# A change to a kernel

A Trainium2 kernel in Tile. Each change is traced through the code before it is run; then its result is given, and at the end why.

## The inputs

From the reference program:

~~~python
D_MODEL = 1024
BATCH = 1
SEQ = 256
DEPTH = 1
HEAD_DIM = 64
N_HEADS = 4
BRANCH_W = N_HEADS * HEAD_DIM
N_BRANCH = 4
Q_BLOCK = 128
CMP_BLOCK = 32
SEL_BLOCK = 64
SEL_TOPK = 16
NSA_WINDOW = 512
SWA_WINDOW = 128
SWA_KV_HEADS = 2
RET_CHUNK = 128
RMS_EPS = 1e-6
LN_EPS = 1e-5
NEG_INF = -1e30
TINY = 1e-30
FORCED_SCORE = 1e4
IN_WIDTHS = (
    BRANCH_W, 6 * HEAD_DIM, 3 * N_HEADS, BRANCH_W,
    BRANCH_W, SWA_KV_HEADS * HEAD_DIM, SWA_KV_HEADS * HEAD_DIM, BRANCH_W,
    BRANCH_W, BRANCH_W, BRANCH_W, BRANCH_W,
    BRANCH_W, BRANCH_W, BRANCH_W, BRANCH_W,
)
IN_W = sum(IN_WIDTHS)
IN_OFFSETS = tuple(int(v) for v in np.cumsum(IN_WIDTHS)[:-1])
DEPTH_2 = 2
N_A_LAYERS = DEPTH_2 // 2
N_B_LAYERS = DEPTH_2 - N_A_LAYERS
CONV_WIDTH = 31
DIFF_HEADS = 8
DIFF_HEAD_DIM = 64
DIFF_V_DIM = 2 * DIFF_HEAD_DIM
ROT_DIM = DIFF_HEAD_DIM // 4
ROPE_THETA = 500000.0
MEM_TOKENS = 256
MEM_HEADS = 4
MEM_HEAD_DIM = D_MODEL // MEM_HEADS
SUBLN_EPS = 1e-5
def setup_inputs(seed=0):
    out = dict(first_inputs(seed))
    for name, value in second_inputs(seed + 1).items():
        if name != "x":
            out[name + "_2"] = value
    return out
def setup_inputs(seed=0):
    import zlib
    import numpy as np
    out = dict(_drawn_inputs(seed))
    spreads = {}
    factors = {'b_ada': 3.063,
     'norm_g': 3.098,
     'cmp_pos': 8.0,
     'sink': 8.0,
     'norm_mix_2': 3.468,
     'norm_mem_2': 8.0,
     'norm_ffn_2': 3.117,
     'norm_final_2': 2.963,
     'conv_b_pw1_2': 5.93,
     'conv_ln_g_2': 2.907,
     'conv_ln_b_2': 5.5,
     'conv_b_pw2_2': 3.209,
     'kv_norm_2': 4.857,
     'diff_lambda_k1_2': 4.685,
     'diff_lambda_k2_2': 5.248,
     'diff_subln_g_2': 6.195}
    for name, (base, spread) in spreads.items():
        noise = np.random.default_rng([zlib.crc32(name.encode()), seed]).standard_normal(out[name].shape)
        drawn = base * np.exp(spread * noise) if base else spread * noise
        out[name] = jnp.asarray(drawn.astype(out[name].dtype))
    for name, factor in factors.items():
        out[name] = (out[name] * factor).astype(out[name].dtype)
    return out
~~~

## The kernel

This version passes the check below. Parts that the changes do not touch are left out, as marked.

~~~python
import math
from contextlib import ExitStack
import numpy as np
import concourse.bass as bass
import concourse.tile as tile
from concourse import mybir
F32 = mybir.dt.float32
F32R = mybir.dt.float32r
I32 = mybir.dt.int32
AF = mybir.ActivationFunctionType
ALU = mybir.AluOpType
AX = mybir.AxisListType
PSUM = bass.MemoryType.PSUM
P = 128
D = 1024
S = 256
HID = 2816
UW = 2048
TINY = 1e-30
NEG = -8e30
LAMBDA_INIT = 0.8 - 0.6 * math.exp(-0.3)
A_Q, A_KV, A_G, A_Z = 0, 256, 640, 652
B_Q, B_K, B_V, B_Z = 908, 1164, 1292, 1420
C_Q, C_K, C_V, C_Z = 1676, 1932, 2188, 2444
D_Q, D_K, D_V, D_Z = 2700, 2956, 3212, 3468
def _cols(*spans):
    return np.concatenate([np.arange(a, a + n) for a, n in spans])
# ... lines 28 to 42 left out
_START = "mm" + "am" * 12 + "mm"
def _units():
    u = []
    def fm(key, mat, n, cols=None):
        for j in range(0, n, 256):
            u.append((f"{key}{j // 256}", mat, cols, 0, 8, j, min(256, n - j)))
    def tm(key, mat, n, cols=None, nw=512):
        for j in range(0, n, nw):
            for k in range(2):
                u.append((f"{key}{j // nw}k{k}", mat, cols, 4 * k, 4, j, min(nw, n - j)))
# ... lines 53 to 64 left out
    todo = [(i, n) for i in range(4) for n in range(2)]
# ... lines 66 to 76 left out
    def mem_ffn(i):
        tm(f"mq{i}_", f"mem_w_q{i}", D)
        tm(f"mo{i}_", f"mem_w_o{i}", D)
        for j in range(HID // 256):
            u.append((f"fg{i}_{j}", f"ffn_w_gate{i}", None, 0, 8, 256 * j, 256))
            u.append((f"fu{i}_{j}", f"ffn_w_up{i}", None, 0, 8, 256 * j, 256))
            u.append((f"fd{i}_{j}", f"ffn_w_down{i}", None, 2 * j, 2, 0, D))
# ... lines 84 to 90 left out
UNITS = _units()
UIDX = {u[0]: i for i, u in enumerate(UNITS)}
_COLS = [("c", 8), ("b_ada", 24), ("norm_g", 8), ("b_pw1", 16), ("b_dw", 8), ("w_dw", 256),
# ... lines 94 to 96 left out
COFF, NCOL = {}, 0
# ... lines 98 to 100 left out
_ROWS = ["final_g", "norm_final", "b_pw2", "small"]
ROFF = {n: i for i, n in enumerate(_ROWS)}
_TABS = [("ident", 128), ("cau", 256), ("strict", 128), ("cmpb", 64), ("cmpm", 16), ("invf", 8), ("eye32", 32)]
TOFF, NTAB = {}, 0
# ... lines 105 to 107 left out
def _tables():
# ... lines 109 to 124 left out
    tab["eye32"] = 0.5 * np.tile(np.eye(32), (4, 1))
# ... lines 126 to 134 left out
def _fm(v):
    return np.asarray(v).reshape(-1, P).T
# ... lines 137 to 148 left out
    for i, (_, m, cols, k0, kc, n0, nw) in enumerate(UNITS):
# ... lines 150 to 180 left out
    tabs, bias, dec = _tables()
# ... lines 182 to 184 left out
def body(ctx, tc, a, out, dbg=None):
    nc = tc.nc
    dbg = dbg or {}
    V, A, T, SY = nc.vector, nc.scalar, nc.tensor, nc.sync
    cp = ctx.enter_context(tc.tile_pool(name="cp", bufs=1))
    ring = ctx.enter_context(tc.tile_pool(name="ring", bufs=1))
    acts = ctx.enter_context(tc.tile_pool(name="acts", bufs=1))
    sm = ctx.enter_context(tc.tile_pool(name="sm", bufs=3))
    pm = ctx.enter_context(tc.tile_pool(name="pm", bufs=4, space=PSUM))
    pa = ctx.enter_context(tc.tile_pool(name="pa", bufs=4, space=PSUM))
    dr = ctx.enter_context(tc.tile_pool(name="dr", bufs=1, space=bass.MemoryType.DRAM))
    uid = [0]
    def nm(s):
        uid[0] += 1
        return f"{s}_{uid[0]}"
    def tl(pool, tag, w, bufs=1, dt=F32):
        return pool.tile([P, w], dt, tag=tag, name=nm(tag), bufs=bufs)
    def smt(tag, w):
        return sm.tile([P, w], F32, tag=tag, name=nm(tag), bufs=3)
    def mmp():
        return pm.tile([P, 512], F32, tag="mm", name=nm("mm"))
    def atp():
        return pa.tile([P, 512], F32, tag="at", name=nm("at"))
    def dump(name, ap):
        if name in dbg:
            SY.dma_start(dbg[name], ap)
    tabs = cp.tile([P, NTAB], F32, name="tabs")
    cols = cp.tile([P, NCOL], F32, name="cols")
    srow = cp.tile([P, 320], F32, name="srow")
    x = cp.tile([P, 2, D], F32, name="x")
    def tab(n):
        return tabs[:, TOFF[n]:TOFF[n] + dict(_TABS)[n]]
    def col(n, i=0, w=1):
        return cols[:, COFF[n] + i:COFF[n] + i + w]
    ident = tab("ident")
    def bcrow(n):
        t = tl(sm, "bc", D, 2)
        SY.dma_start(t, a["rows"][ROFF[n]:ROFF[n] + 1, :].to_broadcast([P, D]))
        return t
    def raw_unit(key):
        i = UIDX[key]
        kc, nw = UNITS[i][4], UNITS[i][6]
        t = tl(ring, "raw", UW, 3)
        SY.dma_start(t[:, :kc * nw], a["w"][i, :, :kc * nw])
        return t, kc, nw
    def split_into(hi, lo, src):
        A.copy(hi, src)
        V.tensor_tensor(lo, src, hi.bitcast(F32), ALU.subtract)
    def unit(key):
        t, kc, nw = raw_unit(key)
        r = []
        step = D if kc == 8 or kc * nw == D else kc * nw // 2
        for s in range(0, kc * nw, step):
            hi, lo = tl(ring, "whi", D, 5, F32R), tl(ring, "wlo", D, 5, F32R)
            split_into(hi[:, :step], lo[:, :step], t[:, s:s + step])
            r.append(tuple(z[:, :step].rearrange("p (k n) -> p k n", n=P if kc == 8 else nw) for z in (hi, lo)))
        return r
    def fmv(t):
        return t.rearrange("p (b k t) -> p b k t", b=2, k=8)
    def new_act():
        return fmv(tl(acts, "act", UW, 4, F32R)), fmv(tl(acts, "act", UW, 4, F32R))
    def to_fm(o, act, w):
        (xh, xl), (wh, wl) = act, w
        for k in range(8):
            for i, (w_, x_) in enumerate(((wh, xh), (wh, xl), (wl, xh))):
                T.matmul(o, w_[:, k, :], x_[:, :, k, :], start=k == 0 and i == 0, stop=k == 7 and i == 2)
    def to_tm(o, act, b, ws, nsl=slice(None)):
        xh, xl = act
        tot = sum(w[0].shape[1] for w in ws)
        k = 0
        for wh, wl in ws:
            for kk in range(wh.shape[1]):
                for i, (x_, w_) in enumerate(((xh, wh), (xl, wh), (xh, wl))):
                    T.matmul(o, x_[:, b, k, :], w_[:, kk, nsl], start=k == 0 and i == 0, stop=k == tot - 1 and i == 2)
                k += 1
    def tm_phase(key, act, fin, nb=2):
        for n in range(nb):
            ws = unit(f"{key}{n}k0") + unit(f"{key}{n}k1")
            nw = ws[0][0].shape[2]
            for b in range(2):
                p = mmp()
                to_tm(p[:, :nw], act, b, ws)
                fin(b, n, p)
    MAGIC = 0x5F3759DF - (1 << 22) - (1 << 31)
    def rsqrt(hv, n):
        y = smt(f"rsy{n}", n)
        t = smt(f"rst{n}", n)
        V.tensor_scalar(t.bitcast(I32), hv.bitcast(I32), 1, None, ALU.logical_shift_right)
        V.tensor_scalar(y.bitcast(I32), t.bitcast(I32), -1, MAGIC, ALU.mult, ALU.add)
        for _ in range(3):
            V.tensor_tensor(t, y, y, ALU.mult)
            V.tensor_tensor(t, t, hv, ALU.mult)
            y2 = smt(f"rsy{n}", n)
            V.scalar_tensor_tensor(y2, t, 1.5, y, ALU.subtract, ALU.mult)
            y = y2
        return y
    def transposes(srcs):
        p = atp()
        for c, s in enumerate(srcs):
            T.transpose(p[:, c * P:(c + 1) * P], s, ident)
        return p[:, :len(srcs) * P]
    def k_t(p):
        return p.rearrange("p (k t) -> p k t", t=P)
    def chunks(src, c0, n=4):
        return [src[:, (c0 + c) * P:(c0 + c + 1) * P] for c in range(n)]
    def tm_to_act(act, b, src):
        for c0 in (0, 4):
            p = k_t(transposes(chunks(src, c0)))
            split_into(act[0][:, b, c0:c0 + 4, :], act[1][:, b, c0:c0 + 4, :], p)
    def x_acts(*gains):
        r = [new_act() for _ in gains]
        for n in range(2):
            for b in range(2):
                p = k_t(transposes(chunks(x[:, b, :], 4 * n)))
                for act, g in zip(r, gains):
                    f = tl(sm, "xs", 512, 3)
                    V.tensor_tensor(k_t(f), p, g[:, 4 * n:4 * n + 4, None].to_broadcast([P, 4, P]), ALU.mult)
                    split_into(act[0][:, b, 4 * n:4 * n + 4, :], act[1][:, b, 4 * n:4 * n + 4, :], k_t(f))
        return r
    def x_stat(b, eps=1e-6):
        ss, hv = smt("ss", 2), smt("hv", 1)
        for n in range(2):
            A.activation(tl(sm, "junk", 512, 1), x[:, b, n * 512:n * 512 + 512], AF.Square, accum_out=ss[:, n:n + 1])
        V.tensor_tensor(hv, ss[:, 0:1], ss[:, 1:2], ALU.add)
        V.tensor_scalar(hv, hv, 0.5 / D, 0.5 * eps, ALU.mult, ALU.add)
        return rsqrt(hv, 1)
    def over_partitions(r):
        t = tl(sm, "rbc", 256, 2)
        A.copy(t, transposes([z.to_broadcast([P, P]) for z in r]))
        return t
    def transposed(pool, pieces, bufs=3):
        r = []
        for s in range(0, len(pieces), 4):
            part = pieces[s:s + 4]
            p = transposes(part)
            t = tl(pool, "pt", 512, bufs)
            (A.copy if (s // 4) % 2 == 0 else V.tensor_copy)(t[:, :P * len(part)], p)
            r += chunks(t, 0, len(part))
        return r
    def fin_half(b, n, p, scale=0.5):
        nsl = slice(n * 512, n * 512 + 512)
        V.scalar_tensor_tensor(x[:, b, nsl], p, scale, x[:, b, nsl], ALU.mult, ALU.add)
    def fin_add(b, n, p):
        nsl = slice(n * 512, n * 512 + 512)
        V.tensor_tensor(x[:, b, nsl], p, x[:, b, nsl], ALU.add)
    FMAX = -3.0e38
    kvd = [[dr.tile([P, UW], F32, name=f"kvd{i}{j}") for j in range(2)] for i in range(2)]
    rope = cp.tile([P, 2, 2, 8], F32, name="rope")
    lam = cp.tile([P, 1], F32, name="lam")
    subg = cp.tile([P, 1], F32, name="subg")
    gq = cp.tile([P, 8], F32, name="gq")
    with tc.tile_pool(name="p0", bufs=1) as p0:
# ... lines 337 to 380 left out
        csil = p0.tile([P, 8, 32], F32, name="csil")
        V.tensor_copy(csil, ct[:, :, None].to_broadcast([P, 8, 32]))
        mod = cp.tile([P, 24], F32, name="mod")
# ... lines 384 to 412 left out
        gs = cp.tile([P, 8], F32, name="gs")
        V.scalar_tensor_tensor(gs, mod[:, 8:16], 1.0, col("norm_g", 0, 8), ALU.add, ALU.mult)
        hact = new_act()
# ... lines 416 to 424 left out
        posi = cp.tile([P, 2], I32, name="posi")
        SY.dma_start(posi, a["posn"])
        posf = cp.tile([P, 2], F32, name="posf")
# ... lines 428 to 431 left out
        BIGC = float(1.5 * 2 ** 23)
# ... lines 433 to 445 left out
        r1, r2 = smt("turns", 16), smt("turns", 16)
# ... lines 447 to 462 left out
    with tc.tile_pool(name="p1", bufs=1) as p1:
# ... lines 464 to 468 left out
        vt = p1.tile([P, 2, 512], F32, name="vt")
        dvt = p1.tile([P, 2, 268], F32, name="dvt")
        def fm_unit(key):
            p = mmp()
            for j, w in enumerate(unit(key + "0")):
                to_fm(p[:, j * 256:j * 256 + 256], hact, w)
            return p
# ... lines 476 to 498 left out
        cs = p1.tile([P, 4, 32], F32, name="cs")
# ... lines 500 to 505 left out
        kc = p1.tile([P, 8], F32, name="kc")
# ... lines 507 to 509 left out
        vcbd = p1.tile([P, 256], F32, name="vcbd")
# ... lines 511 to 518 left out
        def fin_z(i):
            def fin(b, n, p):
                z = p1.tile([P, 512], F32, name=nm("z"))
                zt = tl(p1, "t2", 512, 5)
                A.activation(zt, p, AF.Tanh, scale=0.5)
                V.scalar_tensor_tensor(z, zt, 1.0, p, ALU.add, ALU.mult)
                sz[i][b], sz[i + 1][b] = z[:, :256], z[:, 256:]
            return fin
        tm_phase("zab", hact, fin_z(0), 1)
        tm_phase("zcd", hact, fin_z(2), 1)
        tg = p1.tile([P, 2, 12], F32, name="tg")
        A.activation(tg, dvt[:, :, 256:268], AF.Tanh, scale=0.5)
        yh, yl = (tl(acts, "act", UW, 4, F32R).rearrange("p (i b k t) -> p i b k t", i=4, b=2, k=2) for _ in range(2))
        def finish_branch(i, b, o, sc):
            y = tl(p1, "y", 256, 2)
            V.scalar_tensor_tensor(y, o, sc, sz[i][b], ALU.mult, ALU.mult)
            dump(f"y{i}{b}", y)
            split_into(yh[:, i, b], yl[:, i, b], k_t(transposes(chunks(y, 0, 2))))
        def t2():
            return tl(p1, "t2", 512, 5)
        def half(i):
            return slice(64 * i, 64 * i + 64)
# ... lines 541 to 594 left out
        def scores(qn, kn, b, half_of, chunk_of, kchunk_of):
            nk = P * (b + 1)
            ps, n, r = [atp(), atp()], [0, 0], []
            for h in range(4):
                hf = half_of(h)
                o = ps[hf][:, n[hf] * 256:n[hf] * 256 + nk]
                n[hf] += 1
                T.matmul(o, qk[qn][half(hf), chunk_of(h), b * P:b * P + P], qk[kn][half(hf), kchunk_of(h), :nk])
                r.append(o)
            return r
        def weigh(b, av, col_of):
            todo = [(h, kb) for h in range(4) for kb in range(b + 1)]
            pts = transposed(p1, [av[h][:, kb * P:(kb + 1) * P] for h, kb in todo])
            o = atp()
            for (h, kb), pt in zip(todo, pts):
                c = col_of(h)
                T.matmul(o[:, half(h)], pt, vt[:, kb, c:c + 64], start=kb == 0, stop=kb == b)
            return o[:, :256]
        def h_d(t):
            return t.rearrange("p (h d) -> p h d", d=64)
        def swa(b):
# ... lines 616 to 698 left out
        swab = swat.rearrange("p (h k) -> p h k", h=4)
        def fm_pair(key, n0, c0, n1=None, c1=None):
            p = fm_unit(key)
            for n, c, j, cpy in ((n0, c0, 0, A.copy), (n1, c1, 1, V.tensor_copy)):
                if n:
                    if n not in qk:
                        qk[n] = f2()
                    cpy(qk[n][:, c, :], p[:, 256 * j:256 * j + 256])
# ... lines 707 to 717 left out
        mgd = tl(p1, "mgd", UW).rearrange("p (b n) -> p b n", b=2)
        tms = {}
        def merge_gate(i, n):
            ws = unit(f"mg{i}_{n}k0") + unit(f"mg{i}_{n}k1")
            tv = tms[i, n] = tl(p1, "tm", D, 3).rearrange("p (b n) -> p b n", b=2)
            for b in range(2):
                p = mmp()
                to_tm(p, hact, b, ws)
                A.activation(tv[:, b], p, AF.Tanh, scale=0.5)
        def project(i, n):
            w = unit(f"br{i}_{n}")
            nsl = slice(n * 512, n * 512 + 512)
            tv = tms.pop((i, n))
            for b in range(2):
                p = mmp()
                to_tm(p, (yh[:, i], yl[:, i]), b, w)
                if i == 0:
                    V.scalar_tensor_tensor(mgd[:, b, nsl], tv[:, b], 1.0, p, ALU.add, ALU.mult)
                else:
                    t = t2()
                    V.scalar_tensor_tensor(t, tv[:, b], 1.0, p, ALU.add, ALU.mult)
                    V.tensor_tensor(mgd[:, b, nsl], mgd[:, b, nsl], t, ALU.add)
        todo = [(i, n) for i in range(4) for n in range(2)]
        for k, (i, n) in enumerate(todo):
            merge_gate(i, n)
            if k > 1:
                project(*todo[k - 2])
        project(*todo[6])
        project(*todo[7])
        dump("mgd", mgd)
        gact = new_act()
        for b in range(2):
            tm_to_act(gact, b, mgd[:, b, :])
        gateb = tl(p1, "tm", D, 3)
        for c0 in (0, 4):
            A.copy(gateb[:, c0 * P:(c0 + 4) * P], transposes([gq[:, c0 + c:c0 + c + 1].to_broadcast([P, P]) for c in range(4)]))
        def fin_out(b, n, p):
            nsl = slice(n * 512, n * 512 + 512)
            t = t2()
            V.tensor_tensor(t, p, gateb[:, nsl], ALU.mult)
            V.tensor_tensor(x[:, b, nsl], x[:, b, nsl], t, ALU.add)
        tm_phase("wo", gact, fin_out)
    fgm = smt("fgm", 8)
    V.tensor_tensor(fgm, col("final_g", 0, 8), col("norm_mix0", 0, 8), ALU.mult)
    hact, = x_acts(fgm)
    fg, bp = bcrow("final_g"), bcrow("b_pw2")
    rr = []
    for b in range(2):
        r1 = x_stat(b)
        V.scalar_tensor_tensor(x[:, b, :], x[:, b, :], r1, fg, ALU.mult, ALU.mult)
        dump("x1", x)
        r = smt("r12", 1)
        V.tensor_tensor(r, r1, x_stat(b), ALU.mult)
        rr.append(r)
    rbc = over_partitions(rr)
    for b in range(2):
        V.tensor_tensor(x[:, b, :], x[:, b, :], bp, ALU.add)
    with tc.tile_pool(name="p2", bufs=1) as p2:
        bgh = p2.tile([P, 8], F32, name="bgh")
        V.tensor_scalar(bgh, col("b_pw1", 8, 8), 0.5, None, ALU.mult)
        u = p2.tile([P, 8, 288], F32, name="u")
        V.memset(u[:, :, 0:30], 0.0)
        V.memset(u[:, :, 286:288], 0.0)
        cacc = p2.tile([P, 8, 256], F32, name="cacc")
        eye32 = tab("eye32")[:, None, :].to_broadcast([P, 32, 32])
        for j in range(4):
# ... lines 784 to 796 left out
            rep = p2.tile([P, 4, 2, 284], F32, tag="rep", name=nm("rep"), bufs=2)
# ... lines 798 to 805 left out
            for jj in range(2):
                c = 2 * j + jj
                wd = p2.tile([P, 8, 4, 32], F32, tag="wd", name=nm("wd"), bufs=2)
# ... lines 809 to 820 left out
        sact = new_act()
        for b in range(2):
# ... lines 823 to 833 left out
            for c0 in (0, 4):
                p = transposes(chunks(v, c0))
                t, z = tl(p2, "lnt", 512, 2), tl(p2, "lnz", 512, 2)
                for i in range(4):
                    c, sl = c0 + i, slice(i * P, i * P + P)
                    A.activation(t[:, sl], p[:, sl], AF.Tanh, bias=lbh[:, c:c + 1], scale=lgh[:, c:c + 1])
                    V.tensor_scalar(z[:, sl], p[:, sl], col("ln_g", c), col("ln_b", c), ALU.mult, ALU.add)
                V.scalar_tensor_tensor(z, t, 1.0, z, ALU.add, ALU.mult)
                split_into(sact[0][:, b, c0:c0 + 4, :], sact[1][:, b, c0:c0 + 4, :], k_t(z))
        tm_phase("pwo", sact, fin_half)
    dump("x2", x)
    def mem_attention(i):
        with tc.tile_pool(name=f"pm{i}", bufs=1) as pp:
            kTt, vvt = tl(pp, "kT", UW), tl(pp, "vv", UW)
            SY.dma_start(kTt, kvd[i][0])
            SY.dma_start(vvt, kvd[i][1])
            kT = kTt.rearrange("p (c m) -> p c m", c=8)
            vv = vvt.rearrange("p (b n) -> p b n", b=2)
            hact, = x_acts(col(f"norm_mem{i}", 0, 8))
            r = [x_stat(b) for b in range(2)]
            qt = [tl(pp, "qt", D, 2) for _ in range(2)]
            tm_phase(f"mq{i}_", hact, lambda b, n, p: A.activation(qt[b][:, n * 512:n * 512 + 512], p, AF.Copy, scale=r[b]))
            oact = new_act()
            for b in range(2):
                qT = tl(pp, "qT", D, 2)
                for c0 in (0, 4):
                    V.tensor_copy(qT[:, c0 * P:c0 * P + 512], transposes(chunks(qt[b], c0)))
                e = tl(pp, "e", D, 2)
                nx, den, rd = smt("nx", 4), smt("den4", 4), smt("rd4", 4)
                for hp in range(2):
                    p = atp()
                    hs = slice(2 * hp, 2 * hp + 2)
                    for h in (2 * hp, 2 * hp + 1):
                        for c in range(2):
                            cc = 2 * h + c
                            T.matmul(p[:, (h % 2) * 256:(h % 2) * 256 + 256], qT[:, cc * P:cc * P + P], kT[:, cc, :],
                                     start=c == 0, stop=c == 1)
                    V.tensor_reduce(nx[:, hs], p.rearrange("p (h m) -> p h m", h=2), AX.X, ALU.max, negate=True)
                    V.tensor_scalar(nx[:, hs], nx[:, hs], 0.0625, None, ALU.mult)
                    for h in (2 * hp, 2 * hp + 1):
                        A.activation(e[:, h * 256:h * 256 + 256], p[:, (h % 2) * 256:(h % 2) * 256 + 256], AF.Exp,
                                     bias=nx[:, h:h + 1], scale=0.0625, accum_out=den[:, h:h + 1])
                    V.reciprocal(rd[:, hs], den[:, hs])
                    for h in (2 * hp, 2 * hp + 1):
                        V.tensor_scalar(e[:, h * 256:h * 256 + 256], e[:, h * 256:h * 256 + 256], rd[:, h:h + 1], None, ALU.mult)
                pts = transposed(pp, chunks(e, 0, 8))
                for g in range(2):
                    p = atp()
                    for c in range(4):
                        cc = 4 * g + c
                        for kb in range(2):
                            T.matmul(p[:, c * P:c * P + P], vv[:, kb, cc * P:cc * P + P], pts[2 * (cc // 2) + kb],
                                     start=kb == 0, stop=kb == 1)
                    split_into(oact[0][:, b, 4 * g:4 * g + 4, :], oact[1][:, b, 4 * g:4 * g + 4, :], k_t(p))
            tm_phase(f"mo{i}_", oact, fin_add)
    def ffn(i):
        with tc.tile_pool(name=f"pf{i}", bufs=1) as pp:
            hact, = x_acts(col(f"norm_ffn{i}", 0, 8))
            r = [x_stat(b) for b in range(2)]
            rbc = over_partitions(r)
            rh = []
            for b in range(2):
                rh.append(smt("rh", 1))
                V.tensor_scalar(rh[b], r[b], 0.5, None, ALU.mult)
            acc = [[mmp(), mmp()] for _ in range(2)]
            nj = HID // 256
            def down(j, ud, hh, hl):
                for jj in range(2):
                    wh, wl = ud[jj]
                    for b in range(2):
                        bs = slice(b * P, b * P + P)
                        for n in range(2):
                            nsl = slice(n * 512, n * 512 + 512)
                            for q, (h_, w_) in enumerate(((hh, wh), (hl, wh), (hh, wl))):
                                T.matmul(acc[b][n], h_[:, jj, bs], w_[:, 0, nsl], start=j + jj + q == 0,
                                         stop=j == nj - 1 and jj == 1 and q == 2)
            prev = None
            for j in range(nj):
                ug, uu = unit(f"fg{i}_{j}"), unit(f"fu{i}_{j}")
                hh, hl = (tl(pp, n, 512, 2, F32R).rearrange("p (c t) -> p c t", c=2) for n in ("hidh", "hidl"))
                for jj in range(2):
                    p = atp()
                    to_fm(p[:, 0:256], hact, ug[jj])
                    to_fm(p[:, 256:512], hact, uu[jj])
                    t, f = tl(pp, "ft", 256, 2), tl(pp, "ff", 256, 2)
                    V.tensor_tensor(f, p[:, 0:256], rbc, ALU.mult)
                    A.activation(t, f, AF.Tanh, scale=0.5)
                    V.scalar_tensor_tensor(f, t, 1.0, f, ALU.add, ALU.mult)
                    V.tensor_tensor(f, f, p[:, 256:512], ALU.mult)
                    split_into(hh[:, jj, :], hl[:, jj, :], f)
                if prev is not None:
                    down(*prev)
                prev = (j, unit(f"fd{i}_{j}"), hh, hl)
            down(*prev)
            for b in range(2):
                for n in range(2):
                    fin_half(b, n, acc[b][n], rh[b])
    def rotate(pool, t, b):
        tv = t.rearrange("p (g d) -> p g d", g=8)
        a1, a2 = tv[:, :, 0:8], tv[:, :, 8:16]
        cs_ = rope[:, 0, b, None, :].to_broadcast([P, 8, 8])
        sn_ = rope[:, 1, b, None, :].to_broadcast([P, 8, 8])
        w = [tl(pool, f"ro{k}", 64, 2).rearrange("p (g d) -> p g d", g=8) for k in range(4)]
        V.tensor_tensor(w[0], a1, cs_, ALU.mult)
        V.tensor_tensor(w[1], a2, sn_, ALU.mult)
        V.tensor_tensor(w[2], a1, sn_, ALU.mult)
        V.tensor_tensor(w[3], a2, cs_, ALU.mult)
        V.tensor_tensor(a1, w[0], w[1], ALU.subtract)
        V.tensor_tensor(a2, w[2], w[3], ALU.add)
    def diff_attention():
        with tc.tile_pool(name="pd", bufs=1) as pp:
            kact, qact = x_acts(col("kv_norm", 0, 8), col("norm_mix1", 0, 8))
            r = [x_stat(b) for b in range(2)]
            kT = tl(pp, "kT", UW).rearrange("p (h t) -> p h t", h=8)
            qT = tl(pp, "qT", UW).rearrange("p (h t) -> p h t", h=8)
            vs = tl(pp, "vs", UW).rearrange("p (b n) -> p b n", b=2)
            def side(dst, key, act):
                def fin(b, n, p):
                    t = tl(pp, "qt", 512, 4)
                    A.activation(t, p, AF.Copy, scale=r[b])
                    rotate(pp, t, b)
                    A.copy(dst[:, 4 * n:4 * n + 4, b * P:b * P + P], k_t(transposes(chunks(t, 0))))
                tm_phase(key, act, fin)
            side(kT, "dk", kact)
            side(qT, "dqs", qact)
            dens = [[smt(f"{n}{b}", 16) for n in ("den16", "rd16", "lr16")] for b in range(2)]
            def weights_of(b, h2):
                nk = P * (b + 1)
                den, rd, lr = dens[b]
                denv, rdv = (z.rearrange("p (h c) -> p h c", c=2) for z in (den, rd))
                ps = [atp(), atp()]
                m, nx = smt("m4", 4), smt("nx", 4)
                for hh in range(2):
                    h = 2 * h2 + hh
                    for c in range(2):
                        sl = slice(64 * c, 64 * c + 64)
                        T.matmul(ps[c][:, hh * 256:hh * 256 + nk], qT[sl, h, b * P:b * P + P], kT[sl, h, :nk])
                ev = tl(pp, "e", D, 4).rearrange("p (h c k) -> p h c k", h=2, c=2)[:, :, :, :nk]
                for hh in range(2):
                    for c in range(2):
                        i_ = 2 * hh + c
                        V.tensor_tensor_reduce(out=ev[:, hh, c], in0=ps[c][:, hh * 256:hh * 256 + nk],
                                               in1=tab("cau")[:, 256 - nk:], scale=1.0, scalar=FMAX, op0=ALU.add,
                                               op1=ALU.max, accum_out=m[:, i_:i_ + 1])
                V.tensor_scalar(nx, m, -0.125, None, ALU.mult)
                for hh in range(2):
                    for c in range(2):
                        i_ = 2 * hh + c
                        A.activation(ev[:, hh, c], ev[:, hh, c], AF.Exp, bias=nx[:, i_:i_ + 1], scale=0.125,
                                     accum_out=den[:, 4 * h2 + i_:4 * h2 + i_ + 1])
                V.reciprocal(rd[:, 4 * h2:4 * h2 + 4], den[:, 4 * h2:4 * h2 + 4])
                hs = slice(2 * h2, 2 * h2 + 2)
                V.tensor_tensor(lr[:, hs], denv[:, hs, 0], rdv[:, hs, 1], ALU.mult)
                V.tensor_scalar(lr[:, hs], lr[:, hs], lam, -1.0, ALU.mult, ALU.mult)
                for hh in range(2):
                    V.scalar_tensor_tensor(ev[:, hh, 0], ev[:, hh, 1], lr[:, 2 * h2 + hh:2 * h2 + hh + 1], ev[:, hh, 0],
                                           ALU.mult, ALU.add)
                todo = [(hh, kb) for hh in range(2) for kb in range(b + 1)]
                return zip(todo, transposed(pp, [ev[:, hh, 0, kb * P:kb * P + P] for hh, kb in todo], 6))
            pend = [weights_of(0, h2) for h2 in range(4)]
            tm_phase("dvs", kact, lambda b, n, p: A.activation(vs[:, b, n * 512:n * 512 + 512], p, AF.Copy, scale=r[b]))
            oact = new_act()
            for b in (0, 1):
                rdv = dens[b][1].rearrange("p (h c) -> p h c", c=2)
                o = [mmp(), mmp()]
                for h2 in range(4):
                    for (hh, kb), pt in pend[h2] if b == 0 else weights_of(b, h2):
                        h = 2 * h2 + hh
                        T.matmul(o[h // 4][:, (h % 4) * P:(h % 4) * P + P], pt, vs[:, kb, h * P:h * P + P],
                                 start=kb == 0, stop=kb == b)
                ot, ss, sq = tl(pp, "ot", D, 2), smt("ss8", 8), tl(pp, "e", D, 4)
                otv = ot.rearrange("p (h d) -> p h d", h=8)
                for g in range(2):
                    V.tensor_tensor(otv[:, 4 * g:4 * g + 4], o[g].rearrange("p (h d) -> p h d", h=4),
                                    rdv[:, 4 * g:4 * g + 4, 0:1].to_broadcast([P, 4, P]), ALU.mult)
                A.activation(sq, ot, AF.Square)
                V.tensor_reduce(ss, sq.rearrange("p (h d) -> p h d", h=8), AX.X, ALU.add)
                V.tensor_scalar(ss, ss, 0.5 / P, 0.5e-5, ALU.mult, ALU.add)
                rr = rsqrt(ss, 8)
                V.tensor_tensor(otv, otv, rr[:, :, None].to_broadcast([P, 8, P]), ALU.mult)
                for c0 in (0, 4):
                    pv = k_t(transposes(chunks(ot, c0)))
                    hi = oact[0][:, b, c0:c0 + 4, :]
                    A.activation(hi, pv, AF.Copy, scale=subg)
                    V.scalar_tensor_tensor(oact[1][:, b, c0:c0 + 4, :], pv, subg, hi.bitcast(F32), ALU.mult, ALU.subtract)
            tm_phase("dos", oact, fin_add)
    mem_attention(0)
    dump("x3", x)
    ffn(0)
    dump("x4", x)
    diff_attention()
    dump("x5", x)
    mem_attention(1)
    dump("x6", x)
    ffn(1)
    nf = bcrow("norm_final")
    ov = out.rearrange("o (b p) n -> p (o b) n", b=2)
    for b in range(2):
        r = x_stat(b)
        for n in range(2):
            nsl = slice(n * 512, n * 512 + 512)
            y = tl(sm, "xs", 512, 3)
            V.scalar_tensor_tensor(y, x[:, b, nsl], r, nf[:, nsl], ALU.mult, ALU.mult)
            SY.dma_start(ov[:, b, nsl], y)
def build(arrays, dbg=None):
    import concourse.bacc as bacc
    nc = bacc.Bacc("TRN2", target_bir_lowering=False, num_devices=1)
    a = {k: nc.dram_tensor(f"in_{k}", v.shape, mybir.dt.from_np(v.dtype), kind="ExternalInput").ap() for k, v in arrays.items()}
    out = nc.dram_tensor("out_0_dram", (1, S, D), F32, kind="ExternalOutput").ap()
    d = None
    if dbg:
        d = {k: nc.dram_tensor("dbg_" + k, s, F32, kind="ExternalOutput").ap() for k, s in dbg.items() if k != "stop"}
        d["stop"] = dbg.get("stop")
    with tile.TileContext(nc) as tc, ExitStack() as ctx:
        body(ctx, tc, a, out, d)
    return nc
def kernel(**inputs):
    from concourse.bass_utils import run_bass_kernel_spmd
    arrays = _arrays(inputs)
    nc = build(arrays)
    r = run_bass_kernel_spmd(nc, [{f"in_{k}": v for k, v in arrays.items()}], core_ids=[0])
    return r.results[0]["out_0_dram"]
~~~

## The check

Each version is built for the chip and then run in the instruction-level simulator with its race detector on. The run must end, and the outputs must be finite and agree with the reference within bounds. A version can fail by a data race, a semaphore race, a deadlock, NaN or inf, wrong values, a read of memory that it has not written, or a refusal by the build. The simulator fills memory that was never written with NaN and refuses most reads of bytes that still belong to an earlier tile. Tile gives a tile its slot at its first write; tiles of one tag take their slots in the order in which the code first writes them, while other ready work may be reordered; a deadlock over slots is found when the kernel is built.

## Change 1, to the kernel above

~~~diff
--- before.py
+++ after.py
@@ -272,8 +272,11 @@
         V.tensor_scalar(t.bitcast(I32), hv.bitcast(I32), 1, None, ALU.logical_shift_right)
         V.tensor_scalar(y.bitcast(I32), t.bitcast(I32), -1, MAGIC, ALU.mult, ALU.add)
         for _ in range(3):
-            V.tensor_tensor(t, y, y, ALU.mult)
-            V.tensor_tensor(t, t, hv, ALU.mult)
+            if n == 1:
+                V.scalar_tensor_tensor(t, y, hv, y, ALU.mult, ALU.mult)
+            else:
+                V.tensor_tensor(t, y, y, ALU.mult)
+                V.tensor_tensor(t, t, hv, ALU.mult)
             y2 = smt(f"rsy{n}", n)
             V.scalar_tensor_tensor(y2, t, 1.5, y, ALU.subtract, ALU.mult)
             y = y2
@@ -287,27 +290,35 @@
         return p.rearrange("p (k t) -> p k t", t=P)
     def chunks(src, c0, n=4):
         return [src[:, (c0 + c) * P:(c0 + c + 1) * P] for c in range(n)]
-    def tm_to_act(act, b, src):
-        for c0 in (0, 4):
-            p = k_t(transposes(chunks(src, c0)))
-            split_into(act[0][:, b, c0:c0 + 4, :], act[1][:, b, c0:c0 + 4, :], p)
-    def x_acts(*gains):
-        r = [new_act() for _ in gains]
-        for n in range(2):
-            for b in range(2):
-                p = k_t(transposes(chunks(x[:, b, :], 4 * n)))
-                for act, g in zip(r, gains):
-                    f = tl(sm, "xs", 512, 3)
-                    V.tensor_tensor(k_t(f), p, g[:, 4 * n:4 * n + 4, None].to_broadcast([P, 4, P]), ALU.mult)
-                    split_into(act[0][:, b, 4 * n:4 * n + 4, :], act[1][:, b, 4 * n:4 * n + 4, :], k_t(f))
-        return r
-    def x_stat(b, eps=1e-6):
-        ss, hv = smt("ss", 2), smt("hv", 1)
-        for n in range(2):
-            A.activation(tl(sm, "junk", 512, 1), x[:, b, n * 512:n * 512 + 512], AF.Square, accum_out=ss[:, n:n + 1])
-        V.tensor_tensor(hv, ss[:, 0:1], ss[:, 1:2], ALU.add)
-        V.tensor_scalar(hv, hv, 0.5 / D, 0.5 * eps, ALU.mult, ALU.add)
-        return rsqrt(hv, 1)
+    class Prep:
+        def __init__(self, *gains):
+            self.gains, self.acts, self.hv, self.r = gains, None, {}, [None, None]
+        def part(self, b, n, stat=True):
+            if self.acts is None:
+                self.acts = [new_act() for _ in self.gains]
+            xb = x[:, b, n * 512:n * 512 + 512]
+            p = transposes(chunks(xb, 0))
+            for (hi, lo), g in zip(self.acts, self.gains):
+                for i in range(4):
+                    c, sl = 4 * n + i, slice(i * P, i * P + P)
+                    A.activation(hi[:, b, c, :], p[:, sl], AF.Copy, scale=g[:, c:c + 1])
+                    V.scalar_tensor_tensor(lo[:, b, c, :], p[:, sl], g[:, c:c + 1], hi[:, b, c, :].bitcast(F32), ALU.mult, ALU.subtract)
+            if stat:
+                self.stat(b, n)
+        def stat(self, b, n, eps=1e-6):
+            ss, hv = smt("ss", 1), smt("hv", 1)
+            A.activation(tl(sm, "junk", 512, 1), x[:, b, n * 512:n * 512 + 512], AF.Square, accum_out=ss)
+            if n == 0:
+                V.tensor_scalar(hv, ss, 0.5 / D, 0.5 * eps, ALU.mult, ALU.add)
+                self.hv[b] = hv
+            else:
+                V.scalar_tensor_tensor(hv, ss, 0.5 / D, self.hv[b], ALU.mult, ALU.add)
+                self.r[b] = rsqrt(hv, 1)
+    def x_stat(b):
+        q = Prep()
+        q.stat(b, 0)
+        q.stat(b, 1)
+        return q.r[b]
     def over_partitions(r):
         t = tl(sm, "rbc", 256, 2)
         A.copy(t, transposes([z.to_broadcast([P, P]) for z in r]))
@@ -321,12 +332,13 @@
             (A.copy if (s // 4) % 2 == 0 else V.tensor_copy)(t[:, :P * len(part)], p)
             r += chunks(t, 0, len(part))
         return r
-    def fin_half(b, n, p, scale=0.5):
-        nsl = slice(n * 512, n * 512 + 512)
-        V.scalar_tensor_tensor(x[:, b, nsl], p, scale, x[:, b, nsl], ALU.mult, ALU.add)
-    def fin_add(b, n, p):
-        nsl = slice(n * 512, n * 512 + 512)
-        V.tensor_tensor(x[:, b, nsl], p, x[:, b, nsl], ALU.add)
+    def fin_x(nxt, scale=0.5):
+        def fin(b, n, p):
+            nsl = slice(n * 512, n * 512 + 512)
+            V.scalar_tensor_tensor(x[:, b, nsl], p, scale if isinstance(scale, float) else scale[b], x[:, b, nsl], ALU.mult, ALU.add)
+            if nxt is not None:
+                nxt.part(b, n)
+        return fin
     FMAX = -3.0e38
     kvd = [[dr.tile([P, UW], F32, name=f"kvd{i}{j}") for j in range(2)] for i in range(2)]
     rope = cp.tile([P, 2, 2, 8], F32, name="rope")
@@ -742,12 +754,18 @@
             merge_gate(i, n)
             if k > 1:
                 project(*todo[k - 2])
+        gact = [None]
+        def merged(n):
+            if gact[0] is None:
+                gact[0] = new_act()
+            for b in range(2):
+                p = k_t(transposes(chunks(mgd[:, b, :], 4 * n)))
+                split_into(gact[0][0][:, b, 4 * n:4 * n + 4, :], gact[0][1][:, b, 4 * n:4 * n + 4, :], p)
         project(*todo[6])
+        merged(0)
         project(*todo[7])
+        merged(1)
         dump("mgd", mgd)
-        gact = new_act()
-        for b in range(2):
-            tm_to_act(gact, b, mgd[:, b, :])
         gateb = tl(p1, "tm", D, 3)
         for c0 in (0, 4):
             A.copy(gateb[:, c0 * P:(c0 + 4) * P], transposes([gq[:, c0 + c:c0 + c + 1].to_broadcast([P, P]) for c in range(4)]))
@@ -756,14 +774,16 @@
             t = t2()
             V.tensor_tensor(t, p, gateb[:, nsl], ALU.mult)
             V.tensor_tensor(x[:, b, nsl], x[:, b, nsl], t, ALU.add)
-        tm_phase("wo", gact, fin_out)
-    fgm = smt("fgm", 8)
-    V.tensor_tensor(fgm, col("final_g", 0, 8), col("norm_mix0", 0, 8), ALU.mult)
-    hact, = x_acts(fgm)
+            nxt.part(b, n)
+        fgm = cp.tile([P, 8], F32, name="fgm")
+        V.tensor_tensor(fgm, col("final_g", 0, 8), col("norm_mix0", 0, 8), ALU.mult)
+        nxt = Prep(fgm)
+        tm_phase("wo", gact[0], fin_out)
+    hact = nxt.acts[0]
     fg, bp = bcrow("final_g"), bcrow("b_pw2")
     rr = []
     for b in range(2):
-        r1 = x_stat(b)
+        r1 = nxt.r[b]
         V.scalar_tensor_tensor(x[:, b, :], x[:, b, :], r1, fg, ALU.mult, ALU.mult)
         dump("x1", x)
         r = smt("r12", 1)
@@ -840,56 +860,53 @@
                     V.tensor_scalar(z[:, sl], p[:, sl], col("ln_g", c), col("ln_b", c), ALU.mult, ALU.add)
                 V.scalar_tensor_tensor(z, t, 1.0, z, ALU.add, ALU.mult)
                 split_into(sact[0][:, b, c0:c0 + 4, :], sact[1][:, b, c0:c0 + 4, :], k_t(z))
-        tm_phase("pwo", sact, fin_half)
+        nxt = Prep(col("norm_mem0", 0, 8))
+        tm_phase("pwo", sact, fin_x(nxt))
     dump("x2", x)
-    def mem_attention(i):
+    def mem_attention(i, prep):
         with tc.tile_pool(name=f"pm{i}", bufs=1) as pp:
             kTt, vvt = tl(pp, "kT", UW), tl(pp, "vv", UW)
             SY.dma_start(kTt, kvd[i][0])
             SY.dma_start(vvt, kvd[i][1])
             kT = kTt.rearrange("p (c m) -> p c m", c=8)
             vv = vvt.rearrange("p (b n) -> p b n", b=2)
-            hact, = x_acts(col(f"norm_mem{i}", 0, 8))
-            r = [x_stat(b) for b in range(2)]
-            qt = [tl(pp, "qt", D, 2) for _ in range(2)]
-            tm_phase(f"mq{i}_", hact, lambda b, n, p: A.activation(qt[b][:, n * 512:n * 512 + 512], p, AF.Copy, scale=r[b]))
-            oact = new_act()
-            for b in range(2):
-                qT = tl(pp, "qT", D, 2)
-                for c0 in (0, 4):
-                    V.tensor_copy(qT[:, c0 * P:c0 * P + 512], transposes(chunks(qt[b], c0)))
-                e = tl(pp, "e", D, 2)
-                nx, den, rd = smt("nx", 4), smt("den4", 4), smt("rd4", 4)
-                for hp in range(2):
-                    p = atp()
-                    hs = slice(2 * hp, 2 * hp + 2)
-                    for h in (2 * hp, 2 * hp + 1):
-                        for c in range(2):
-                            cc = 2 * h + c
-                            T.matmul(p[:, (h % 2) * 256:(h % 2) * 256 + 256], qT[:, cc * P:cc * P + P], kT[:, cc, :],
-                                     start=c == 0, stop=c == 1)
-                    V.tensor_reduce(nx[:, hs], p.rearrange("p (h m) -> p h m", h=2), AX.X, ALU.max, negate=True)
-                    V.tensor_scalar(nx[:, hs], nx[:, hs], 0.0625, None, ALU.mult)
-                    for h in (2 * hp, 2 * hp + 1):
-                        A.activation(e[:, h * 256:h * 256 + 256], p[:, (h % 2) * 256:(h % 2) * 256 + 256], AF.Exp,
-                                     bias=nx[:, h:h + 1], scale=0.0625, accum_out=den[:, h:h + 1])
-                    V.reciprocal(rd[:, hs], den[:, hs])
-                    for h in (2 * hp, 2 * hp + 1):
-                        V.tensor_scalar(e[:, h * 256:h * 256 + 256], e[:, h * 256:h * 256 + 256], rd[:, h:h + 1], None, ALU.mult)
-                pts = transposed(pp, chunks(e, 0, 8))
-                for g in range(2):
-                    p = atp()
-                    for c in range(4):
-                        cc = 4 * g + c
-                        for kb in range(2):
-                            T.matmul(p[:, c * P:c * P + P], vv[:, kb, cc * P:cc * P + P], pts[2 * (cc // 2) + kb],
-                                     start=kb == 0, stop=kb == 1)
-                    split_into(oact[0][:, b, 4 * g:4 * g + 4, :], oact[1][:, b, 4 * g:4 * g + 4, :], k_t(p))
-            tm_phase(f"mo{i}_", oact, fin_add)
-    def ffn(i):
+            hact, r = prep.acts[0], prep.r
+            oact = []
+            def heads(b, n, pq):
+                if not oact:
+                    oact.append(new_act())
+                qt, qT, e = tl(pp, "qt", 512, 3), tl(pp, "qT", 512, 3), tl(pp, "e", 512, 3)
+                A.activation(qt, pq, AF.Copy, scale=r[b])
+                V.tensor_copy(qT, transposes(chunks(qt, 0)))
+                nx, den, rd = smt("nx", 2), smt("den2", 2), smt("rd2", 2)
+                p = atp()
+                for h in range(2):
+                    for c in range(2):
+                        cc = 2 * h + c
+                        T.matmul(p[:, h * 256:h * 256 + 256], qT[:, cc * P:cc * P + P], kT[:, 4 * n + cc, :], start=c == 0, stop=c == 1)
+                V.tensor_reduce(nx, p.rearrange("p (h m) -> p h m", h=2), AX.X, ALU.max, negate=True)
+                V.tensor_scalar(nx, nx, 0.0625, None, ALU.mult)
+                for h in range(2):
+                    hs = slice(h * 256, h * 256 + 256)
+                    A.activation(e[:, hs], p[:, hs], AF.Exp, bias=nx[:, h:h + 1], scale=0.0625, accum_out=den[:, h:h + 1])
+                V.reciprocal(rd, den)
+                for h in range(2):
+                    hs = slice(h * 256, h * 256 + 256)
+                    V.tensor_scalar(e[:, hs], e[:, hs], rd[:, h:h + 1], None, ALU.mult)
+                pts = transposed(pp, chunks(e, 0))
+                p = atp()
+                for c in range(4):
+                    cc = 4 * n + c
+                    for kb in range(2):
+                        T.matmul(p[:, c * P:c * P + P], vv[:, kb, cc * P:cc * P + P], pts[2 * (c // 2) + kb], start=kb == 0, stop=kb == 1)
+                split_into(oact[0][0][:, b, 4 * n:4 * n + 4, :], oact[0][1][:, b, 4 * n:4 * n + 4, :], k_t(p))
+            tm_phase(f"mq{i}_", hact, heads)
+            nxt = Prep(col(f"norm_ffn{i}", 0, 8))
+            tm_phase(f"mo{i}_", oact[0], fin_x(nxt, 1.0))
+        return nxt
+    def ffn(i, prep, nxt):
         with tc.tile_pool(name=f"pf{i}", bufs=1) as pp:
-            hact, = x_acts(col(f"norm_ffn{i}", 0, 8))
-            r = [x_stat(b) for b in range(2)]
+            hact, r = prep.acts[0], prep.r
             rbc = over_partitions(r)
             rh = []
             for b in range(2):
@@ -898,10 +915,10 @@
             acc = [[mmp(), mmp()] for _ in range(2)]
             nj = HID // 256
             def down(j, ud, hh, hl):
-                for jj in range(2):
-                    wh, wl = ud[jj]
-                    for b in range(2):
-                        bs = slice(b * P, b * P + P)
+                for b in range(2):
+                    bs = slice(b * P, b * P + P)
+                    for jj in range(2):
+                        wh, wl = ud[jj]
                         for n in range(2):
                             nsl = slice(n * 512, n * 512 + 512)
                             for q, (h_, w_) in enumerate(((hh, wh), (hl, wh), (hh, wl))):
@@ -927,7 +944,7 @@
             down(*prev)
             for b in range(2):
                 for n in range(2):
-                    fin_half(b, n, acc[b][n], rh[b])
+                    fin_x(nxt, rh)(b, n, acc[b][n])
     def rotate(pool, t, b):
         tv = t.rearrange("p (g d) -> p g d", g=8)
         a1, a2 = tv[:, :, 0:8], tv[:, :, 8:16]
@@ -940,22 +957,24 @@
         V.tensor_tensor(w[3], a2, cs_, ALU.mult)
         V.tensor_tensor(a1, w[0], w[1], ALU.subtract)
         V.tensor_tensor(a2, w[2], w[3], ALU.add)
-    def diff_attention():
+    def diff_attention(prep, nxt):
         with tc.tile_pool(name="pd", bufs=1) as pp:
-            kact, qact = x_acts(col("kv_norm", 0, 8), col("norm_mix1", 0, 8))
-            r = [x_stat(b) for b in range(2)]
+            (kact, qact), r = prep.acts, prep.r
             kT = tl(pp, "kT", UW).rearrange("p (h t) -> p h t", h=8)
             qT = tl(pp, "qT", UW).rearrange("p (h t) -> p h t", h=8)
             vs = tl(pp, "vs", UW).rearrange("p (b n) -> p b n", b=2)
-            def side(dst, key, act):
+            def side(dst, key, act, then):
                 def fin(b, n, p):
                     t = tl(pp, "qt", 512, 4)
                     A.activation(t, p, AF.Copy, scale=r[b])
                     rotate(pp, t, b)
                     A.copy(dst[:, 4 * n:4 * n + 4, b * P:b * P + P], k_t(transposes(chunks(t, 0))))
+                    if then is not None:
+                        for h2 in (2 * n, 2 * n + 1):
+                            pend[b, h2] = then(b, h2)
                 tm_phase(key, act, fin)
-            side(kT, "dk", kact)
-            side(qT, "dqs", qact)
+            pend = {}
+            side(kT, "dk", kact, None)
             dens = [[smt(f"{n}{b}", 16) for n in ("den16", "rd16", "lr16")] for b in range(2)]
             def weights_of(b, h2):
                 nk = P * (b + 1)
@@ -968,7 +987,7 @@
                     for c in range(2):
                         sl = slice(64 * c, 64 * c + 64)
                         T.matmul(ps[c][:, hh * 256:hh * 256 + nk], qT[sl, h, b * P:b * P + P], kT[sl, h, :nk])
-                ev = tl(pp, "e", D, 4).rearrange("p (h c k) -> p h c k", h=2, c=2)[:, :, :, :nk]
+                ev = tl(pp, "e", D, 3).rearrange("p (h c k) -> p h c k", h=2, c=2)[:, :, :, :nk]
                 for hh in range(2):
                     for c in range(2):
                         i_ = 2 * hh + c
@@ -989,43 +1008,50 @@
                     V.scalar_tensor_tensor(ev[:, hh, 0], ev[:, hh, 1], lr[:, 2 * h2 + hh:2 * h2 + hh + 1], ev[:, hh, 0],
                                            ALU.mult, ALU.add)
                 todo = [(hh, kb) for hh in range(2) for kb in range(b + 1)]
-                return zip(todo, transposed(pp, [ev[:, hh, 0, kb * P:kb * P + P] for hh, kb in todo], 6))
-            pend = [weights_of(0, h2) for h2 in range(4)]
-            tm_phase("dvs", kact, lambda b, n, p: A.activation(vs[:, b, n * 512:n * 512 + 512], p, AF.Copy, scale=r[b]))
-            oact = new_act()
-            for b in (0, 1):
-                rdv = dens[b][1].rearrange("p (h c) -> p h c", c=2)
-                o = [mmp(), mmp()]
-                for h2 in range(4):
-                    for (hh, kb), pt in pend[h2] if b == 0 else weights_of(b, h2):
+                return list(zip(todo, transposed(pp, [ev[:, hh, 0, kb * P:kb * P + P] for hh, kb in todo], 8)))
+            side(qT, "dqs", qact, weights_of)
+            oact = []
+            def outputs(b, g):
+                if not oact:
+                    oact.append(new_act())
+                o = mmp()
+                for h2 in (2 * g, 2 * g + 1):
+                    for (hh, kb), pt in pend[b, h2]:
                         h = 2 * h2 + hh
-                        T.matmul(o[h // 4][:, (h % 4) * P:(h % 4) * P + P], pt, vs[:, kb, h * P:h * P + P],
-                                 start=kb == 0, stop=kb == b)
-                ot, ss, sq = tl(pp, "ot", D, 2), smt("ss8", 8), tl(pp, "e", D, 4)
-                otv = ot.rearrange("p (h d) -> p h d", h=8)
-                for g in range(2):
-                    V.tensor_tensor(otv[:, 4 * g:4 * g + 4], o[g].rearrange("p (h d) -> p h d", h=4),
-                                    rdv[:, 4 * g:4 * g + 4, 0:1].to_broadcast([P, 4, P]), ALU.mult)
-                A.activation(sq, ot, AF.Square)
-                V.tensor_reduce(ss, sq.rearrange("p (h d) -> p h d", h=8), AX.X, ALU.add)
-                V.tensor_scalar(ss, ss, 0.5 / P, 0.5e-5, ALU.mult, ALU.add)
-                rr = rsqrt(ss, 8)
-                V.tensor_tensor(otv, otv, rr[:, :, None].to_broadcast([P, 8, P]), ALU.mult)
-                for c0 in (0, 4):
-                    pv = k_t(transposes(chunks(ot, c0)))
-                    hi = oact[0][:, b, c0:c0 + 4, :]
-                    A.activation(hi, pv, AF.Copy, scale=subg)
-                    V.scalar_tensor_tensor(oact[1][:, b, c0:c0 + 4, :], pv, subg, hi.bitcast(F32), ALU.mult, ALU.subtract)
-            tm_phase("dos", oact, fin_add)
-    mem_attention(0)
+                        T.matmul(o[:, (h % 4) * P:(h % 4) * P + P], pt, vs[:, kb, h * P:h * P + P], start=kb == 0, stop=kb == b)
+                hs = slice(4 * g, 4 * g + 4)
+                rd = dens[b][1].rearrange("p (h c) -> p h c", c=2)[:, hs, 0]
+                h_d = lambda t: t.rearrange("p (h d) -> p h d", h=4)
+                ss, rq, ot, sq = smt("ss4", 4), smt("rq", 4), tl(pp, "qt", 512, 4), tl(pp, "qt", 512, 4)
+                A.activation(sq, o, AF.Square)
+                V.tensor_tensor(rq, rd, rd, ALU.mult)
+                V.tensor_scalar(rq, rq, 0.5 / P, None, ALU.mult)
+                V.tensor_reduce(ss, h_d(sq), AX.X, ALU.add)
+                V.tensor_tensor(ss, ss, rq, ALU.mult)
+                V.tensor_scalar(ss, ss, 0.5e-5, None, ALU.add)
+                rr, sc = rsqrt(ss, 4), smt("sc4", 4)
+                V.tensor_tensor(sc, rr, rd, ALU.mult)
+                V.tensor_tensor(h_d(ot), h_d(o), sc[:, :, None].to_broadcast([P, 4, P]), ALU.mult)
+                pv = k_t(transposes(chunks(ot, 0)))
+                hi = oact[0][0][:, b, hs, :]
+                A.activation(hi, pv, AF.Copy, scale=subg)
+                V.scalar_tensor_tensor(oact[0][1][:, b, hs, :], pv, subg, hi.bitcast(F32), ALU.mult, ALU.subtract)
+            def fin_v(b, n, p):
+                A.activation(vs[:, b, n * 512:n * 512 + 512], p, AF.Copy, scale=r[b])
+                outputs(b, n)
+            tm_phase("dvs", kact, fin_v)
+            tm_phase("dos", oact[0], fin_x(nxt, 1.0))
+    nxt = mem_attention(0, nxt)
     dump("x3", x)
-    ffn(0)
+    dprep = Prep(col("kv_norm", 0, 8), col("norm_mix1", 0, 8))
+    ffn(0, nxt, dprep)
     dump("x4", x)
-    diff_attention()
+    nxt = Prep(col("norm_mem1", 0, 8))
+    diff_attention(dprep, nxt)
     dump("x5", x)
-    mem_attention(1)
+    nxt = mem_attention(1, nxt)
     dump("x6", x)
-    ffn(1)
+    ffn(1, nxt, None)
     nf = bcrow("norm_final")
     ov = out.rearrange("o (b p) n -> p (o b) n", b=2)
     for b in range(2):
~~~

### Trace

1. Hunks in order.
- `rsqrt`: fused op for n == 1; tags `rsy1`, `rst1`.
- `Prep` replaces `x_acts`/`x_stat`; tags `act` (4 slots), `at`, `ss`, `hv`, `junk`; lazy `new_act()`.
- `fin_x` replaces `fin_half`/`fin_add` and calls `nxt.part` after each x update.
- `merged(n)`: `gact` built in two halves, the first between the last two `project` calls and the second after them.
- `fin_out` calls `nxt.part`; `fgm` moves to `cp`; `r1 = nxt.r[b]`.
- `pwo` feeds `Prep(norm_mem0)`.
- `mem_attention`: `heads` runs inside the `mq` phase; `oact` lazy; `qt`, `qT`, `e` at 512 wide, 3 slots.
- `ffn`: loop order in `down`; final `fin_x(nxt, rh)`.
- `diff_attention`: `weights_of` inside `dqs`, `pt` 8 slots, `e` 3 slots, `outputs` inside `dvs`.
- Top level: `dprep` with two gains passed to `ffn(0, ...)`.

2. Slot rule for `act`. `tl(acts, "act", UW, 4, F32R)` has 4 slots and `new_act()` takes two tiles, so two pairs can be live. A slot is taken at a tile's first write and freed after its last access. Each new pair is checked against that count below.

3. `merged(0)`. Does it run out of slots or read `mgd` early? Live pairs: `hact` and `yh, yl`. The last `merge_gate` is at k = 7, and `hact`'s last printed read is there, before `project(*todo[6])`. `gact` takes `hact`'s slots while `yh, yl` wait for `project(*todo[7])`. todo[6] = (3, 0) finishes columns 0:512 of `mgd`, and `merged(0)` reads chunks 0..3, the same 512 columns. todo[7] = (3, 1) precedes `merged(1)`. Other readers of `hact` come earlier in the code, some of them in left-out lines.

4. `wo`, `pwo`, `mq`, `mo`. In `wo`, the `Prep` pair takes the slots of `yh, yl`, whose last read is `project(*todo[7])`; `gact` is the other pair. In p2, `sact` is first written after the `for j in range(4)` loop, with `hact` and the freed `gact` slots. In `pwo` the new pair needs `hact` dead; its readers are in left-out lines 784 to 820, above `sact`. In `mq`, `oact` is written at (n=0, b=0) with `hact` live and `sact` finished: two pairs. In `mo`, the `Prep` pair replaces `hact`, last read at `mq` (n=1, b=1). Every phase holds 4 tiles at most.

5. `rsy1` with 3 slots. Each `rsqrt` makes four tiles y0..y3; y3 is r. In `wo`, r[0] = a3 is made at (n=1, b=0). Then b0, b1 take the two other slots; b1 reads b0, b2 replaces b0 and reads b1, b3 replaces b1. Now a3 and b3 hold two slots and one is free. Next comes:
`r1 = nxt.r[b]`, the x update reading `r1`, then `V.tensor_tensor(r, r1, x_stat(b), ALU.mult)`.
For b = 0, `x_stat(0)` writes c0 into the one free slot. c1 is `V.scalar_tensor_tensor(y2, t, 1.5, y, ...)`, which reads c0 and needs another slot. a3 is released only after the multiply, which needs c3. b3 = `nxt.r[1]` is released only after the b = 1 multiply, which needs d3, and d0..d3 are first written after c1..c3 in tag order. So c1 waits on a3, b3 or c0, and each of those waits on c1. In the passing code only one r1 was live during the second `x_stat(b)`, leaving two slots to rotate. This is a slot cycle on `rsy1`, independent of schedule.

6. Recheck of step 5. Is `bufs` really 3? `smt` passes `bufs=3`, and the tag is `f"rsy{n}"` with n = 1 for both `Prep.stat` and `x_stat`, since both call `rsqrt(hv, 1)`. Can the b = 1 trip run first and free b3? Its x update can, but `V.tensor_tensor(r, r1, x_stat(b), ...)` still reads b3 and needs d3, written behind c1. The cycle stands.

7. `ffn(0, nxt, dprep)`. `dprep.part` makes two pairs, 4 tiles. It is called from `fin_x(nxt, rh)(b, n, acc[b][n])` after `down(*prev)`. Each `acc` completes at j = 10, after the last `to_fm` read of `hact`. The `oact` of `mo0_` is long finished, so all four slots free up. For `rsy1`: the ffn's r[0], r[1] are read only by `over_partitions` and `rh`, at the start, and are released before the new chains.

8. `diff_attention`, `act`. `kact`, `qact` hold 4 slots. `oact` is first written in `outputs(0, 0)` inside `dvs`, after `dqs` has made the last read of `qact`. In `dos`, `kact` is dead after `dvs` (n=1, b=1), so the `Prep` pair fits.

9. `pt` slots. `weights_of(b, h2)` has 2 or 4 pieces, one `transposed` tile each. The eight calls in `dqs` make 8 tiles, all live until `dvs`; `bufs` is 8. Exactly enough. `e` tiles are released by their own transposes, so 3 slots rotate. Causal order: `kT` is complete before `dqs`; `outputs(1, n)` reads `vs[:, 0]` and `vs[:, 1]` for heads 4n..4n+3, written at (n, 0) and (n, 1), in that order.

10. `rsy4` and r in diff. r[0], r[1] stay live in `rsy1` to the end of `dvs`; `outputs` uses `rsqrt(ss, 4)`, tag `rsy4`, so there is no clash. The `dos` chains start after the last `scale=r[b]` read. The same holds in `mq` then `mo`. At the end, `x_stat(b)` in the final loop meets released tiles only.

11. `hv` and `ss`. In `tm_phase` order hv tiles are (b0,n0), (b1,n0), (b0,n1), (b1,n1). The third takes the last slot and reads the first; the fourth reuses the first's slot and reads the second. Three slots suffice. `ss` is now width 1; use of that tag in left-out lines is not visible.

12. Values. `(y * hv) * y` equals the old two steps. hv = ss1·0.5/D + (ss0·0.5/D + 0.5·eps), as before. In `outputs`, ss = Σo²·rd²·0.5/P + 0.5e-5 and `ot = o·rr·rd`, matching the old normalisation, sign included. In `heads`, `kT[:, 4 * n + cc]` and `pts[2 * (c // 2) + kb]` index head 2n + h. In `down`, each `acc[b][n]` is its own tile and still starts at j = jj = q = 0. Each added VectorE op has at most one PSUM tensor input, the limit in the Trainium skill, PSUM — Partial Sum Buffer.

13. Space. `pd` now holds kT, qT, vs 24 KiB, `qt` 8, `e` 12, `pt` 16, against `e` 16, `pt` 12 and `ot` 8 before: 8 KiB less. `pm{i}` shrinks too.

14. Weighing. The `act`, `pt`, `hv` counts and the arithmetic close. The one certain fault is the `rsy1` cycle right after the `wo` phase: `nxt.r[0]` and `nxt.r[1]` pin two of three slots while `x_stat(0)` needs two to iterate. A deadlock over slots is found at build, so the version is expected to fail there as a deadlock, before any simulation.

Verdict before the run: it deadlocks (chance of passing: 4 in 100).

### Result

The version deadlocked.

~~~text
DeadlockException: Deadlock detected!
Tile wd_763_4117 (needed by I-4118, InstTensorTensor from kernel.py::829) is waiting for a slot of tag 'wd' of pool 'p2' (bufs=2); all of that tag's slots are held by wd_745_3901, wd_746_3936.
Tile rsy1_712_3704 (needed by I-3705, InstTensorScalarPtr from kernel.py::281) is waiting for a slot of tag 'rsy1' of pool 'sm' (bufs=3); all of that tag's slots are held by rsy1_689_3621, rsy1_700_3680, rsy1_710_3699.
Tile mm_775_4207 (needed by I-4208, InstMatmult from kernel.py::250) is waiting for a slot of tag 'mm' of pool 'pm' (bufs=4); all of that tag's slots are held by mm_739_3775, mm_741_3829, mm_757_3991, mm_759_4045.
Tile whi_786_4409 (needed by I-4411, InstTensorCopy from kernel.py::231) is waiting for a slot of tag 'whi' of pool 'ring' (bufs=5); all of that tag's slots are held by whi_766_4189, whi_768_4193, whi_771_4199, whi_773_4203, whi_784_4405.
Tile raw_846_4777 (needed by I-4778, InstDMACopy from kernel.py::228) is waiting for a slot of tag 'raw' of pool 'ring' (bufs=3); all of that tag's slots are held by raw_783_4403, raw_788_4413, raw_841_4767.
If the tiles on a line above must be live at the same time, raise bufs= for their tag or give some of them another tag.
  line 1079, in kernel: nc = build(arrays)
  line 1073, in build: with tile.TileContext(nc) as tc, ExitStack() as ctx:
~~~

## Trying a fix

Step 5 found this fault: `rsy1_689` and `rsy1_700` are the pinned `nxt.r[0]` and `nxt.r[1]`, `rsy1_710` is c0, and `rsy1_712` is c1 at line 281. Two slots must rotate beside two pinned results, so `rsy1` needs four slots at both of its allocations.

~~~diff
--- before.py
+++ after.py
@@ -268,5 +268,5 @@
     MAGIC = 0x5F3759DF - (1 << 22) - (1 << 31)
     def rsqrt(hv, n):
-        y = smt(f"rsy{n}", n)
+        y = tl(sm, f"rsy{n}", n, 4)
         t = smt(f"rst{n}", n)
         V.tensor_scalar(t.bitcast(I32), hv.bitcast(I32), 1, None, ALU.logical_shift_right)
@@ -278,5 +278,5 @@
                 V.tensor_tensor(t, y, y, ALU.mult)
                 V.tensor_tensor(t, t, hv, ALU.mult)
-            y2 = smt(f"rsy{n}", n)
+            y2 = tl(sm, f"rsy{n}", n, 4)
             V.scalar_tensor_tensor(y2, t, 1.5, y, ALU.subtract, ALU.mult)
             y = y2
~~~

With `nxt.r[0]` and `nxt.r[1]` held, two slots carry each chain to its last tile, and the b = 0 multiply then frees two more. The waits on `wd`, `mm`, `whi` and `raw` likely follow from the blocked chain. Each `rsy` tag grows by one narrow slot. The remaining risk is a fault hidden behind the deadlock, in space or in left-out lines; the printed slot counts for `act`, `pt` and `hv` close. Chance of passing: 88 in 100.

The patched version passed the check.

The run confirms that four slots in `rsy1` are enough and that no second fault lay behind the deadlock; the patched version was not run on a chip. The patch cures the fault for the check and adds no order. It gives up only one narrow slot per `rsy` tag, also in `rsy4`, where in the printed lines no result had to outlive a later chain. By the same count, a separate tag with three slots for the final `y2` would mend it too, since two pinned results and the new one are then live together; that was not run. The forecast's "likely follow" rests partly on left-out lines.

## Why change 1 failed

A slot frees only after its tile's last access, as step 2 says, and the message lists the two pinned results and c0 as the holders. A helper whose result shares a tag with its own iterates therefore needs its pinned results plus two: here 2 + 2 against 3. The earlier kernel computed `r1 = x_stat(b)` inside the loop, which pinned one result while the next chain ran, so 1 + 2 fitted exactly.

On a chip. The build stops while the instructions are being ordered, so no program exists and nothing reaches a chip.

The trace in hindsight. Steps 5 and 6 decided it and hold: the count of pinned results, and the check of `bufs=3` and the shared tag. Steps 3, 4 and 11 rested partly on left-out lines (readers of `hact`, other uses of `ss`). The patched version differs from the failing one only in the two allocations of `rsqrt`, and its pass settles those doubts for the simulator, with the `act` counts and the 8 `pt` tiles in 8 slots.

To carry over. When a change computes a helper's result earlier and keeps it live longer, check whether that result shares a tag with the helper's own temporaries. Count pinned results plus the tiles a later call must hold at once against `bufs`.
